# A change to a kernel

A Trainium2 kernel in raw Bass. Each change is traced through the code before it is run; then its result is given, and at the end why.

## The inputs

From the reference program:

~~~python
D_MODEL = 1024
BATCH = 1
SEQ = 256
DEPTH = 2
HEAD_DIM = 64
N_HEADS = D_MODEL // HEAD_DIM
A_HEADS = 4
B_HEADS = 6
C_HEADS = N_HEADS - A_HEADS - B_HEADS
A_WIDTH = A_HEADS * HEAD_DIM
B_WIDTH = B_HEADS * HEAD_DIM
C_WIDTH = C_HEADS * HEAD_DIM
A_QK_DIM = HEAD_DIM // 2
ROPE_THETA = 500000.0
ROPE_FRACTION = 4
DILATED_BRANCHES = ((128, 1), (512, 4), (2048, 16))
DENSE_Q_BLOCK = 128
MOBA_BLOCK = 256
MOBA_TOP_K = 3
MOBA_Q_CHUNK = 16
MEM_LEN = 256
MEM_HEADS = 4
MEM_HEAD_DIM = 64
MEM_WIDTH = MEM_HEADS * MEM_HEAD_DIM
D_FF = 2816
NORM_EPS = 1e-6
NEG_INF = -1e30
POS_OFFSET_MAX = 4096
kernel_name = "hymba_style_diff_dilated_moba_macaron"
_drawn_inputs = setup_inputs
def setup_inputs(seed: int = 0) -> dict:
    key = jax.random.key(seed)
    ks = iter(jax.random.split(key, 40))
    L, D, F = DEPTH, D_MODEL, D_FF
    def nrm(shape, fan_in):
        return jax.random.normal(next(ks), shape, jnp.float32) * fan_in ** -0.5
    def gain(shape):
        return 1.0 + 0.01 * jax.random.normal(next(ks), shape, jnp.float32)
    x = jax.random.normal(next(ks), (BATCH, SEQ, D), jnp.float32)
    mem = jax.random.normal(next(ks), (BATCH, MEM_LEN, D), jnp.float32)
    positions = (jnp.arange(SEQ, dtype=jnp.int32)[None, :]
                 + jax.random.randint(next(ks), (BATCH, 1), 0, POS_OFFSET_MAX, dtype=jnp.int32))
    return {
        "x": x,
        "mem": mem,
        "positions": positions,
        "ffn1_norm": gain((L, D)),
        "ffn1_w_gate": nrm((L, D, F), D),
        "ffn1_w_up": nrm((L, D, F), D),
        "ffn1_w_down": nrm((L, F, D), F),
        "mix_norm": gain((L, D)),
        "w_in": nrm((L, D, 3 * D), D),
        "w_out": nrm((L, D, D), D),
        "diff_lambda_q1": 0.1 * jax.random.normal(next(ks), (L, A_QK_DIM), jnp.float32),
        "diff_lambda_k1": 0.1 * jax.random.normal(next(ks), (L, A_QK_DIM), jnp.float32),
        "diff_lambda_q2": 0.1 * jax.random.normal(next(ks), (L, A_QK_DIM), jnp.float32),
        "diff_lambda_k2": 0.1 * jax.random.normal(next(ks), (L, A_QK_DIM), jnp.float32),
        "diff_subln": gain((L, HEAD_DIM)),
        "memq_norm": gain((L, D)),
        "memkv_norm": gain((L, D)),
        "mem_w_q": nrm((L, D, MEM_WIDTH), D),
        "mem_w_kv": nrm((L, D, 2 * MEM_WIDTH), D),
        "mem_w_o": nrm((L, MEM_WIDTH, D), MEM_WIDTH),
        "ffn2_norm": gain((L, D)),
        "ffn2_w_gate": nrm((L, D, F), D),
        "ffn2_w_up": nrm((L, D, F), D),
        "ffn2_w_down": nrm((L, F, D), F),
        "final_norm": gain((D,)),
    }
def setup_inputs(seed=0):
    import zlib
    import numpy as np
    out = dict(_drawn_inputs(seed))
    spreads = {}
    factors = {'ffn1_norm': 8.0,
     'mix_norm': 5.772,
     'diff_subln': 34.508,
     'memq_norm': 8.0,
     'memkv_norm': 8.0,
     'ffn2_norm': 8.0,
     'final_norm': 32.618}
    for name, (base, spread) in spreads.items():
        noise = np.random.default_rng([zlib.crc32(name.encode()), seed]).standard_normal(out[name].shape)
        drawn = base * np.exp(spread * noise) if base else spread * noise
        out[name] = __import__('jax').numpy.asarray(drawn.astype(out[name].dtype))
    for name, factor in factors.items():
        out[name] = (out[name] * factor).astype(out[name].dtype)
    return out
~~~

## The kernel

This version passes the check below. Parts that the changes do not touch are left out, as marked.

~~~python
import math
from contextlib import ExitStack
import numpy as np
import concourse.bass as bass
from concourse import mybir
F32 = mybir.dt.float32
F32R = mybir.dt.float32r
BF16 = mybir.dt.bfloat16
I32 = mybir.dt.int32
ALU = mybir.AluOpType
ACT = mybir.ActivationFunctionType
AX = mybir.AxisListType
P = 128
D = 1024
SEQ = 256
MEM = 256
DEPTH = 2
FF = 2816
HD = 64
A_HEADS, B_HEADS, C_HEADS = 4, 6, 6
A_MAP = HD // 2
MEM_HEADS = 4
# ... lines 23 to 27 left out
TT = SEQ // P
KC = D // P
PIECE = 1024
RING = 6
RAW = 3
STEPS = FF // 256
HALF = 512
AQ, AK, AV = 0, 256, 512
BQ, BK, BV = 768, 1152, 1536
CQ, CK, CV = 1920, 2304, 2688
BLOCKS = 3 * D // HALF
PLACES = 6
P_FFN = 6 * STEPS
P_MID = 40
P_FFN2 = P_FFN + P_MID
P_LAYER = P_FFN2 + P_FFN
# ... lines 44 to 51 stand in the diff
N_PARAMS = 1 + TT + 4 + 1
N_GAINS = 5
K_CAUSAL, K_DILATED, K_ZERO, K_ID, K_ONE, K_FREQ = 0, 384, 768, 1024, 1152, 1280
K_COLS = K_FREQ + NF
def shape_constants():
    out = np.zeros((P, K_COLS), np.float32)
    for tile, first, keys in ((0, 0, 128), (1, 128, 256)):
        delta = (tile * P + np.arange(P))[:, None] - np.arange(keys)[None, :]
        count = np.zeros(delta.shape)
# ... lines 61 to 63 left out
        out[:, K_DILATED + first:K_DILATED + first + keys] = np.where(
            count > 0, math.sqrt(HD) * np.log(np.maximum(count, 1)), NEG)
    out[:, K_ID:K_ID + P] = np.eye(P)
    out[:, K_ONE:K_ONE + P] = 1.0
    theta = np.float32(ROPE_THETA)
    for at, rot in ((0, ROT), (ROT // 2, ROT_A)):
# ... lines 70 to 93 stand in the diff
        heads = heads_of(group)
        for i in range(len(heads) + 3):
            out = []
            if i < len(heads):
                out.append(("scores", heads[i]))
            if 0 <= i - 2 < len(heads):
# ... lines 100 to 107 stand in the diff
    def put(*parts):
        for x in parts:
            ev.extend(x if isinstance(x, list) else [x])
    def gain(*chunks):
        return [("mem_gain", kc) for kc in chunks]
    def qk(*pairs):
        return [("turn_qk", p) for p in pairs]
# ... lines 115 to 118 left out
    else:
        put(("in", (1, 1)), ("in", (1, 2)), ("in", (1, 3)), ("in", (2, 0)))
    put(("store_in", 1), ("rotate", "a"), gain(0, 1), ("in", (2, 1)), gain(2, 3), ("in", (2, 2)), qk(0, 1),
        gain(4, 5), ("in", (2, 3)), next(a), gain(6, 7), ("in", (3, 0)), ("store_in", 2), next(a))
    for j in range(1, 4):
# ... lines 124 to 146 stand in the diff
        heads, part = {}, []
# ... lines 148 to 163 stand in the diff
                count[what] += 1
            part.append((what, arg, n))
        assert piece == layer * P_LAYER + P_FFN2
        layers.append(part)
    return layers, count
def decoder_trunk(nc, t, constants, out):
    layers, count = number_events()
    with ExitStack() as ctx:
        def sb(name, shape, dt=F32):
            return ctx.enter_context(nc.sbuf_tensor(name, shape, dt))
        def sem(name):
            return ctx.enter_context(nc.semaphore(name))
# ... lines 176 to 179 left out
        c_hi = sb("c_hi", [P, KC, SEQ], F32R)
        c_lo = sb("c_lo", [P, KC, SEQ], F32R)
# ... lines 182 to 184 left out
        mem_k = sb("mem_k", [P, 2, MEM])
        mem_q = sb("mem_q", [P, 2, SEQ])
        mem_v = sb("mem_v", [P, TT, MEM_HEADS * HD])
        qkv = sb("qkv", [P, TT, 3 * D])
        qk_cols = sb("qk_cols", [P, 16, SEQ])
        mixed = sb("mixed", [P, TT, D])
        x_in = qkv[:, :, 0:D]
        mem_rows = qkv[:, :, 2 * D:3 * D]
        out_rows = qkv[:, :, 0:D]
        squares = mixed[:, :, :].rearrange("p t (k n) -> p (t k) n", n=SEQ)
# ... lines 195 to 202 stand in the diff
        rot_1 = sb("rot_1", [P, TT, 2 * B_HEADS * ROT])
        rot_2 = sb("rot_2", [P, TT, 2 * B_HEADS * ROT])
        gate = sb("gate", [P, HALF])
# ... lines 206 to 218 left out
        lam = sb("lam", [P, 4, DEPTH, 2])
# ... lines 220 to 224 left out
        sin_h = sb("sin_h", [P, TT, ROT])
        cos_a = sb("cos_a", [P, TT, ROT_A])
        sin_a = sb("sin_a", [P, TT, ROT_A])
# ... lines 228 to 234 stand in the diff
        gains_loaded = sem("gains_loaded")
        x_loaded = [sem(f"x_loaded{i}") for i in range(2)]
        mem_loaded = sem("mem_loaded")
# ... lines 238 to 240 left out
        pieces_used = sem("pieces_used")
# ... lines 242 to 266 left out
        mixed_turned = sem("mixed_turned")
        cols_rounded = sem("cols_rounded")
        cols_split = sem("cols_split")
# ... lines 270 to 275 left out
        rows0_stored = sem("rows0_stored")
        rows1_stored = sem("rows1_stored")
# ... lines 278 to 280 left out
        mem_k_stored = sem("mem_k_stored")
        mem_v_stored = sem("mem_v_stored")
        mem_q_stored = sem("mem_q_stored")
# ... lines 284 to 290 stand in the diff
        mixed_stored = sem("mixed_stored")
        final_loaded = sem("final_loaded")
        out_turned = sem("out_turned")
# ... lines 294 to 297 left out
        def raw(view):
            return view.bitcast(F32)
        def gain_col(layer, which, kc):
            at = (which * DEPTH + layer) * KC + kc
# ... lines 302 to 309 left out
        def last_piece(layer, what, arg):
            return next(n["piece"] for w, a, n in layers[layer] if w == what and a == arg) + 1
        def end_piece(stage):
            layer, which = stage // STAGES, stage % STAGES
            if which == 2:
                return last_piece(layer, "out", KC - 1)
            return layer * P_LAYER + (0, P_FFN, None, P_FFN2)[which]
        def ready_quarter(stage, p):
            if stage == 0:
                return x_turned, p + 1
# ... lines 320 to 325 stand in the diff
            return gain_rows[at:at + DEPTH * KC, :], t[name].rearrange("l (k p) -> (l k) p", p=P)
        owner = {n["map"] + j: n["head"] for part in layers for what, arg, n in part
                 if what == "scores" for j in range(len(arg.maps))}
        place_free = {m: owner[m - PLACES] + 1 for m in owner if m >= PLACES}
        n_heads = count["head"]
        block = ctx.enter_context(nc.Block())
        @block.sync
        def _(sp):
            def load_piece(n, i, source):
                slot = n % RAW
                if n >= RAW:
                    sp.wait_ge(pieces_split, n - RAW + 1 + RING * i)
                sp.dma_start(w_raw[:, slot, :].rearrange("p (k n) -> p k n", n=source.shape[-1]),
                             source).then_inc(weights_loaded[slot], 16)
# ... lines 340 to 391 left out
            sp.wait_ge(applied, n_heads)
# ... lines 393 to 400 left out
        def _(pool):
            count = [0]
            def link(ins):
                count[0] += 1
                ins.then_inc(pool_done, 1)
                pool.wait_ge(pool_done, count[0])
            def load(to, source, signal=params_loaded):
                pool.dma_start(to, source).then_inc(signal, 16)
# ... lines 409 to 418 left out
            def add_squares(stage):
                for p in range(4):
                    pool.wait_ge(x_squared, 4 * stage + p + 1)
                    pool.tensor_tensor(squares[:, 2 * p, :], squares[:, 2 * p, :], squares[:, 2 * p + 1, :],
                                       ALU.add).then_inc(squares_added, 1)
            for layer in range(DEPTH):
                add_squares(STAGES * layer)
                add_squares(STAGES * layer + 1)
                for what, arg, n in layers[layer]:
# ... lines 428 to 431 left out
                    first, heads, wide, rot, cos, sin, blocks = {
# ... lines 433 to 437 left out
                    pool.wait_ge(rows0_stored, layer * BLOCKS + blocks)
                    pool.wait_ge(rows1_stored, layer * BLOCKS + blocks)
# ... lines 440 to 455 left out
        def _(act):
            def prepare(n, i=0, start=False):
                if isinstance(n, int) and not RING <= n < PIECES and not (n < RING and start):
                    return
                slot = n % RING
                act.wait_ge(weights_loaded[n % RAW], 16 * (n // RAW + 1) + 16 * (RING // RAW) * i)
                if n >= RING:
                    act.wait_ge(pieces_used, n - RING + 1 + RING * i)
                act.activation(w_hi[:, slot, :], w_raw[:, n % RAW, :], ACT.Copy).then_inc(pieces_rounded, 1)
# ... lines 465 to 467 left out
            def columns(stage):
                for p in range(4):
                    act.wait_ge(x_updated, 4 * stage + p + 1)
                    if stage < LAST_STAGE:
                        for kc in (2 * p, 2 * p + 1):
                            act.activation(c_hi[:, kc, :], x_cols[:, kc, :], ACT.Copy,
                                           scale=stage_gain(stage, kc)).then_inc(cols_rounded, 1)
# ... lines 475 to 478 left out
            def ffn(f):
# ... lines 480 to 484 left out
                def round_hidden(s, i=0, used=None, to=h_hi):
                    act.wait_ge(hidden_ready, s + 1 + i)
                    if used is not None:
                        act.wait_ge(pieces_used, used + RING * i)
                    act.activation(to[:, :], hidden[:, :], ACT.Copy).then_inc(hidden_rounded, 1)
                ahead(base - 2, 4)
                act.wait_ge(rms_spread, f + 1)
                act.activation(rms_cols[:, :], bank[6][:, 0:SEQ], ACT.Copy).then_inc(rms_cols_ready, 1)
# ... lines 493 to 507 left out
            def middle(layer):
                done = layer * P_LAYER + P_FFN - 2
                for what, arg, n in layers[layer]:
# ... lines 511 to 513 left out
                    if what == "store_in":
                        b = arg
                        act.wait_ge(rms_ready, STAGES * layer + 2)
                        act.wait_ge(pieces_used, last_piece(layer, "in", (b, 3)))
                        act.activation(qkv[:, 0, b * HALF:(b + 1) * HALF], bank[(2 * b) % 4][:, :], ACT.Copy,
                                       scale=rms[:, 3, 0:1]).then_inc(rows0_stored, 1)
                    elif what == "store_k":
                        act.wait_ge(pieces_used, last_piece(layer, "mem_k", 1))
                        act.activation(mem_k[:, :, :], bank[MEM_K][:, :].rearrange("p (k n) -> p k n", k=2),
                                       ACT.Copy).then_inc(mem_k_stored, 1)
                    elif what == "store_q":
                        act.wait_ge(pieces_used, last_piece(layer, "mem_q", 1))
                        act.activation(mem_q[:, :, :], bank[MEM_Q][:, :].rearrange("p (k n) -> p k n", k=2),
                                       ACT.Copy).then_inc(mem_q_stored, 1)
                    elif what == "tables":
# ... lines 529 to 531 left out
                        act.activation(lam[:, 1, :, :], lam[:, 0, :, :], ACT.Exp).then_inc(lambdas_exp, 1)
# ... lines 533 to 538 left out
                    elif what == "turn_mem":
                        act.wait_ge(mem_turned, arg + 1)
                        act.activation(mem_cols[:, 2 * arg:2 * arg + 2, :],
                                       bank[4 + arg % 2][:, :].rearrange("p (k n) -> p k n", k=2),
                                       ACT.Copy).then_inc(mem_cols_ready, 1)
                    elif what == "mem_gain":
                        if arg == 0:
                            act.wait_ge(mem_cols_ready, 4)
                        act.activation(m_hi[:, arg, :], mem_cols[:, arg, :], ACT.Copy,
                                       scale=gain_col(layer, 3, arg)).then_inc(mem_rounded, 1)
                    elif what == "turn_qk":
                        act.wait_ge(qk_turned, n["turn_qk"] + 1)
                        act.activation(qk_cols[:, 2 * arg:2 * arg + 2, :],
# ... lines 552 to 562 stand in the diff
                        for j in range(len(arg.maps)):
                            m = n["map"] + j
                            wide = (128, 256) if arg.group != "m" else (256, 256)
                            act.wait_ge(masked, m + 1)
# ... lines 567 to 575 stand in the diff
                            last.then_inc(exped, 1)
            act.dma_start(const[:, K_ID:K_COLS], constants[:, K_ID:K_COLS]).then_inc(identity_loaded, 16)
            for which in range(2, 5):
                act.dma_start(*gain_load(which)).then_inc(gains_loaded, 16)
            act.wait_ge(gains_turned, 1)
            act.activation(gains[:, :], bank[7][:, 0:10 * KC], ACT.Copy).then_inc(gains_ready, 1)
# ... lines 582 to 596 left out
            for half in range(2):
                at = slice(half * HALF, (half + 1) * HALF)
# ... lines 599 to 601 left out
        def _(dve):
            count = [0]
            def link(ins):
                count[0] += 1
                ins.then_inc(vector_done, 1)
                dve.wait_ge(vector_done, count[0])
            def prepare(n, i=0, start=False):
                if isinstance(n, int) and not RING <= n < PIECES and not (n < RING and start):
                    return
                slot = n % RING
                dve.wait_ge(pieces_rounded, n + 1 + RING * i)
                dve.tensor_tensor(w_lo[:, slot, :], w_raw[:, n % RAW, :], raw(w_hi[:, slot, :]),
                                  ALU.subtract).then_inc(pieces_split, 1)
# ... lines 615 to 633 left out
            def spread(f):
                dve.tensor_scalar(diag[:, 0, :], ident, rms[:, 3, 0:1], None, ALU.mult)
                dve.tensor_scalar(diag[:, 1, :], ident, rms[:, 3, 1:2], None, ALU.mult).then_inc(diag_ready, 1)
            def residual(stage, first=None):
                for p in range(5):
                    if p < 4:
# ... lines 640 to 642 left out
                        if stage:
                            dve.tensor_tensor(x, b, x, ALU.add).then_inc(x_updated, 1)
                        else:
                            dve.tensor_copy(x, b).then_inc(x_updated, 1)
                    if p and first is not None:
# ... lines 648 to 651 left out
                        for k in (2 * q, 2 * q + 1):
                            dve.wait_ge(cols_rounded, first + k + 1)
                            dve.scalar_tensor_tensor(c_lo[:, k, :], x_cols[:, k, :], stage_gain(stage, k),
                                                     raw(c_hi[:, k, :]), ALU.mult,
                                                     ALU.subtract).then_inc(cols_split, 1)
                        if stage == 0 and q < RAW:
                            prepare(q, start=True)
            def ffn(f):
                base = ffn_piece(f)
                s0 = f * STEPS
                def scale_gate(s, used, i=0):
                    dve.wait_ge(pieces_used, used + RING * i)
                    dve.tensor_tensor(gate[:, :].rearrange("p (c n) -> p c n", c=2),
                                      bank[GATE][:, :].rearrange("p (c n) -> p c n", c=2),
                                      rms_cols[:, :].unsqueeze(1).broadcast_to([P, 2, SEQ]),
                                      ALU.mult).then_inc(gates_scaled, 1)
                def multiply(s, used, i=0):
                    dve.wait_ge(gates_active, s + 1 + i)
                    dve.scalar_tensor_tensor(gate[:, :].rearrange("p (c n) -> p c n", c=2),
                                             gate[:, :].rearrange("p (c n) -> p c n", c=2), 0.5,
                                             rms_cols[:, :].unsqueeze(1).broadcast_to([P, 2, SEQ]),
                                             ALU.mult, ALU.mult).then_inc(gates_weighted, 1)
                    dve.wait_ge(pieces_used, used + RING * i)
                    dve.wait_ge(gates_weighted, s + 1 + i)
                    dve.tensor_tensor(hidden[:, :], bank[UP][:, :], gate[:, :], ALU.mult).then_inc(hidden_ready, 1)
                def split_hidden(s, i=0, hi=h_hi, lo=h_lo):
                    dve.wait_ge(hidden_rounded, s + 1 + i)
                    dve.tensor_tensor(lo[:, :], hidden[:, :], raw(hi[:, :]),
                                      ALU.subtract).then_inc(hidden_split, 1)
# ... lines 681 to 698 left out
                scale_gate(s0 + STEPS - 1, n + 2)
                ahead(n, 3)
                multiply(s0 + STEPS - 1, n + 4)
# ... lines 702 to 708 stand in the diff
                link(dve.tensor_reduce(rms_a[:, 0, :], sq_a[:, :, :, :].rearrange("p t h d -> p (t h) d"),
                                       AX.X, ALU.add))
                rsqrt(rms_a[:, 3, :], rms_a[:, 0, :], rms_a[:, 0, :], rms_a[:, 2, :], HD, None)
                flat = out_a[:, :, :, :].rearrange("p t h d -> p (t h) d")
                factor = rms_a[:, 3, :].unsqueeze(2).broadcast_to([P, TT * A_HEADS, HD])
                link(dve.tensor_tensor(flat, flat, factor, ALU.mult))
                g = subln[:, layer, :].unsqueeze(1).broadcast_to([P, A_HEADS, HD])
                for tt in range(TT):
                    last = dve.tensor_tensor(mixed[:, tt, 0:A_HEADS * HD].rearrange("p (h d) -> p h d", d=HD),
                                             out_a[:, tt, :, :], g, ALU.mult)
                last.then_inc(mixed_stored, 1)
            def middle(layer):
                done = layer * P_LAYER + P_FFN - 2
                for what, arg, n in layers[layer]:
# ... lines 723 to 725 left out
                    if what == "store_in":
                        b = arg
                        dve.wait_ge(pieces_used, last_piece(layer, "in", (b, 3)))
                        dve.tensor_scalar(qkv[:, 1, b * HALF:(b + 1) * HALF], bank[(2 * b + 1) % 4][:, :],
                                          rms[:, 3, 1:2], None, ALU.mult).then_inc(rows1_stored, 1)
                    elif what == "store_v":
                        dve.wait_ge(pieces_used, last_piece(layer, "mem_v", 1))
                        dve.tensor_copy(mem_v[:, :, :], bank[MEM_V][:, :].rearrange("p (k n) -> p k n", k=2))\
                           .then_inc(mem_v_stored, 1)
# ... lines 735 to 745 left out
                    elif what == "mem_gain":
                        dve.wait_ge(mem_rounded, layer * KC + arg + 1)
                        dve.scalar_tensor_tensor(m_lo[:, arg, :], mem_cols[:, arg, :], gain_col(layer, 3, arg),
                                                 raw(m_hi[:, arg, :]), ALU.mult, ALU.subtract).then_inc(mem_split, 1)
                    elif what == "norm":
                        norm(STAGES * layer + arg)
                        if arg == 2:
                            link(dve.tensor_scalar(rms_scaled[:, :], rms[:, 3, :], -HD ** -0.5, None, ALU.mult))
# ... lines 754 to 765 stand in the diff
                            dve.wait_ge(scored, m + 1)
                            if m >= PLACES:
                                dve.wait_ge(probs_turned, place_free[m])
                            wide = (128, 256) if arg.group != "m" else (256, 256)
                            at = 0
                            for tt in range(TT):
                                if arg.group == "m":
                                    mask, scale = const[:, K_ZERO:K_ZERO + 256], rms_scaled[:, tt:tt + 1]
                                else:
                                    mask = const[:, arg.mask + at:arg.mask + at + wide[tt]]
# ... lines 776 to 781 left out
                    elif what == "turn":
                        h = n["head"]
                        dve.wait_ge(probs_turned, h + 1)
                        if h >= 2:
# ... lines 786 to 819 stand in the diff
                freq = const[:, K_FREQ:K_FREQ + NF]
                for tt in range(TT):
                    for part in range(2):
                        last = dve.tensor_scalar(angle[:, 0, part, tt, :], freq, pos_f[:, tt:tt + 1], None, ALU.mult)
# ... lines 824 to 879 left out
            for half in range(2):
                dve.wait_ge(out_turned, half + 1)
                at = slice(half * HALF, (half + 1) * HALF)
# ... lines 883 to 888 left out
            for half in range(2):
                at = slice(half * HALF, (half + 1) * HALF)
                dve.tensor_scalar(out_rows[:, 1, at], out_rows[:, 1, at], rms[:, 3, 1:2], None,
                                  ALU.mult).then_inc(out1_ready, 1)
        @block.tensor
        def _(pe):
            reader = {}
            def claim(b):
                if b in reader:
                    pe.wait_ge(*reader[b])
# ... lines 899 to 907 left out
            def signal(ins, c, closing):
                if c == KC - 1:
                    ins.then_inc(pieces_used, 1)
# ... lines 911 to 924 left out
            def ffn(f, cols_at):
                base = ffn_piece(f)
                s0 = f * STEPS
                def columns(n, b, i=0, wait_cols=False, halves=(0, 1)):
                    for half in halves:
                        slot = (n + half) % RING
                        pe.wait_ge(pieces_split, n + half + 1 + RING * i)
                        for k in range(4):
                            kc = 4 * half + k
                            if wait_cols:
                                pe.wait_ge(cols_split, cols_at + kc + 1)
                            for fc in range(2):
                                at = k * 256 + fc * P
# ... lines 938 to 940 left out
                        last.then_inc(pieces_used, 1)
                def down(n, s, first, final, i=0, hi=h_hi, lo=h_lo):
# ... lines 943 to 946 left out
                    for half in range(2):
                        slot = (n + half) % RING
                        pe.wait_ge(pieces_split, n + half + 1 + RING * i)
                        for c in range(KC):
                            at = c % 2 * SEQ
# ... lines 952 to 983 left out
            def half_product(n, half, b, lhs, rhs, ready):
# ... lines 985 to 991 left out
                last.then_inc(pieces_used, 1)
            def full_product(n, kc, first, final):
                pe.wait_ge(pieces_split, n + 1)
                for c in range(KC):
                    if first and c % 2 == 0:
                        claim(c // 2)
                    at = c % 2 * SEQ
# ... lines 999 to 1001 left out
            def middle(layer):
                c0 = layer * T_LAYER
                for what, arg, n in layers[layer]:
                    if what == "in":
# ... lines 1006 to 1008 left out
                        for k in range(2):
                            if b == 0:
                                pe.wait_ge(cols_split, c0 + T_MIX + 2 * j + k + 1)
# ... lines 1012 to 1017 left out
                        last.then_inc(pieces_used, 1)
# ... lines 1019 to 1023 left out
                    elif what == "turn_mem":
# ... lines 1025 to 1027 left out
                        for k in range(2):
                            for tt in range(TT):
                                at = k * 256 + tt * P
# ... lines 1031 to 1034 left out
                    elif what == "mem_k":
                        slot = n["piece"] % RING
                        if arg == 0:
                            claim(MEM_K)
                        half_product(n["piece"], arg, MEM_K, lambda k, kc, j: w(slot, k * 256 + j * P, k * 256 + (j + 1) * P),
                                     lambda k, kc, j: (m_hi[:, kc, :], m_lo[:, kc, :]),
                                     lambda kc: (mem_split, layer * KC + kc + 1))
                        reader[MEM_K] = (mem_k_stored, layer + 1)
# ... lines 1043 to 1054 stand in the diff
                            claim(MEM_Q)
                        half_product(n["piece"], arg, MEM_Q, lambda k, kc, j: w(slot, k * 256 + j * P, k * 256 + (j + 1) * P),
                                     lambda k, kc, j: col(kc, 0, SEQ),
# ... lines 1058 to 1081 stand in the diff
                        claim(b)
                        for k in range(2):
                            blk = 2 * arg + k
                            first = blk * P if blk < 4 else (BQ + (blk - 4) * P if blk < 10 else CQ + (blk - 10) * P)
                            for tt in range(TT):
                                at = k * 256 + tt * P
# ... lines 1088 to 1090 left out
                    elif what == "scores":
# ... lines 1092 to 1095 left out
                        elif not mem:
                            pe.wait_ge(qk_stored, layer * 8 + max(kb for _, kb, _, _ in arg.maps) // 2 + 1)
                        for j, (qb, kb, p0, ps) in enumerate(arg.maps):
# ... lines 1099 to 1101 left out
                            at = 0
                            for tt in range(TT):
                                keys = 256 if mem else (tt + 1) * P
                                q, k = (mem_q, mem_k) if mem else (qk_cols, qk_cols)
                                last = pe.matmul(bank[b][:, at:at + keys], q[p0:p0 + ps, qb, tt * P:(tt + 1) * P],
                                                 k[p0:p0 + ps, kb, 0:keys], start=True, stop=True)
                                at += keys
                            last.then_inc(scored, 1)
# ... lines 1110 to 1149 stand in the diff
                    pe.wait_ge(gains_loaded, 16 * N_GAINS)
                    pe.transpose(bank[7][:, 0:10 * KC], gain_rows[:, :], const[0:10 * KC, K_ID:K_ID + 10 * KC])\
                      .then_inc(gains_turned, 1)
                    reader[7] = (gains_ready, 1)
                pe.wait_ge(x_loaded[p // 2], 16)
                for k in range(2):
                    for tt in range(TT):
                        at = k * 256 + tt * P
# ... lines 1158 to 1184 left out
def kernel(**inputs):
# ... lines 1186 to 1189 left out
    def add(name, a):
# ... lines 1191 to 1199 left out
~~~

## The check

Each version is built for the chip and then run in the instruction-level simulator with its race detector on. The run must end, and the outputs must be finite and agree with the reference within bounds. A version can fail by a data race, a semaphore race, a deadlock, NaN or inf, wrong values, a read of memory that it has not written, or a refusal by the build. The simulator fills memory that was never written with NaN and refuses most reads of bytes that still belong to an earlier tile.

## Change 1, to the kernel above

~~~diff
--- before.py
+++ after.py
@@ -44,8 +44,6 @@
 PIECES = DEPTH * P_LAYER
 STAGES = 4
 LAST_STAGE = STAGES * DEPTH
-MIXED_PAIRS = 5
-BATCHES = 6
 T_FFN1, T_MIX, T_OUT, T_MQ, T_MO, T_FFN2, T_LAYER = 0, 8, 16, 24, 32, 34, 42
 ROT, ROT_A = HD // 4, A_MAP // 4
 NF = ROT // 2 + ROT_A // 2
@@ -70,24 +68,24 @@
         out[:, K_FREQ + at:K_FREQ + at + rot // 2] = theta ** (-np.arange(0, rot, 2, dtype=np.float32) / np.float32(rot))
     return out
 class Head:
-    def __init__(self, group, h, maps, v_col, mask, batch, slot, last):
+    def __init__(self, group, h, maps, v_col, mask, chunk):
         self.group, self.h, self.maps, self.v_col, self.mask = group, h, maps, v_col, mask
-        self.batch, self.slot, self.last = batch, slot, last
+        self.chunk = chunk
 def heads_of(group):
     out = []
     if group == "a":
         for h in range(A_HEADS):
             maps = [((2 * h + j) // 4, 2 + (2 * h + j) // 4, 32 * ((2 * h + j) % 4), 32) for j in (0, 1)]
-            out.append(Head(group, h, maps, AV + h * HD, K_CAUSAL, 4, h, h == 3))
+            out.append(Head(group, h, maps, AV + h * HD, K_CAUSAL, h // 2))
     elif group in "bc":
         q0, k0, v0 = (4, 7, BV) if group == "b" else (10, 13, CV)
         mask = K_DILATED if group == "b" else K_CAUSAL
         for h in range(B_HEADS):
             out.append(Head(group, h, [(q0 + h // 2, k0 + h // 2, 64 * (h % 2), 64)],
-                            v0 + h * HD, mask, 3, h % 3, h % 3 == 2))
+                            v0 + h * HD, mask, (2 if group == "b" else 5) + h // 2))
     else:
         for h in range(MEM_HEADS):
-            out.append(Head(group, h, [(h // 2, h // 2, 64 * (h % 2), 64)], h * HD, K_ZERO, 4, h, h == 3))
+            out.append(Head(group, h, [(h // 2, h // 2, 64 * (h % 2), 64)], h * HD, K_ZERO, KC - 2 + h // 2))
     return out
 def middle_events(layer):
     def steps(group):
@@ -100,8 +98,10 @@
                 out.append(("turn", heads[i - 2]))
             if 0 <= i - 3 < len(heads):
                 out.append(("apply", heads[i - 3]))
-            if group == "a" and 0 <= i - 1 < len(heads):
-                out.append(("combine", heads[i - 1]))
+            if 0 <= i - 1 < len(heads):
+                out.append(("normalise", heads[i - 1]))
+            if group != "a" and 0 <= i - 3 < len(heads) and (i - 3) % 2:
+                out.append(("chunk", heads[i - 3]))
             yield out
     a, b, c, m = (steps(g) for g in "abcm")
     ev = []
@@ -124,23 +124,22 @@
         put(("in", (3, j)), next(a))
     put(("in", (4, 0)), ("store_in", 3), ("rotate", "b"), next(a), ("in", (4, 1)), next(a), ("in", (4, 2)), qk(2, 3),
         ("in", (4, 3)), next(b), ("in", (5, 0)), ("store_in", 4), qk(4), next(b))
-    for j in range(1, 4):
-        put(("in", (5, j)), next(b))
-    put(("mem_k", 0), ("store_in", 5), ("rotate", "c"), next(b), ("turn_mixed", 0), ("mem_k", 1), next(b), ("out", 0),
-        ("store_k", 0), next(b), ("out", 1), qk(5, 6), next(b), ("turn_mixed", 1), next(c), ("out", 2), qk(7),
-        next(c), ("out", 3), next(c), next(c), next(c), next(c), ("turn_mixed", 2), next(c), ("out", 4), next(c),
-        ("out", 5), next(c), ("turn_mixed", 3), ("out", 6), ("out", 7))
+    put(("in", (5, 1)), next(b), ("in", (5, 2)), next(b), ("in", (5, 3)), ("turn_mixed", 0), next(b))
+    put(("mem_k", 0), ("store_in", 5), ("rotate", "c"), next(b), ("mem_k", 1), next(b), ("out", 0),
+        ("store_k", 0), next(b), ("out", 1), qk(5, 6), next(b), ("out", 2), next(c), qk(7), ("out", 3), next(c),
+        next(c), next(c), ("out", 4), next(c), next(c), ("out", 5), next(c), next(c), next(c), ("out", 6),
+        ("out", 7))
     put(("residual", 2), ("mem_v", 0), ("mem_q", 0), ("norm", 2), ("mem_q", 1), ("store_q", 0), next(m),
         ("mem_v", 1), next(m), ("store_v", 0))
     for x in m:
         put(x)
-    put(("turn_mixed", 4), ("mem_o", 0), ("mem_o", 1))
+    put(("mem_o", 0), ("mem_o", 1))
     assert not list(a) + list(b) + list(c)
     return ev
 PIECE_EVENTS = ("in", "out", "mem_k", "mem_v", "mem_q", "mem_o")
-CLOSING = (("out", KC - 1), ("mem_o", 1))
+CLOSING = (("out", KC - 1), ("mem_o", 1), ("mem_q", 1))
 def number_events():
-    count = {"head": 0, "map": 0, "batch": 0, "turn_qk": 0, "turn_mixed": 0}
+    count = {"head": 0, "map": 0, "turn_qk": 0}
     layers = []
     for layer in range(DEPTH):
         piece = layer * P_LAYER + P_FFN
@@ -148,16 +147,15 @@
         events = middle_events(layer)
         for what, arg in events:
             if what == "scores":
-                heads[arg.group, arg.h] = {k: count[k] for k in ("head", "map", "batch")}
+                heads[arg.group, arg.h] = {k: count[k] for k in ("head", "map")}
                 count["head"] += 1
                 count["map"] += len(arg.maps)
-                count["batch"] += arg.last
         for what, arg in events:
             n = {}
             if what in PIECE_EVENTS:
                 n = {"piece": piece}
                 piece += 1
-            elif what in ("scores", "turn", "apply", "combine"):
+            elif what in ("scores", "turn", "apply", "normalise", "chunk"):
                 n = heads[arg.group, arg.h]
             elif what in count:
                 n = {what: count[what]}
@@ -195,8 +193,8 @@
         probs = sb("probs", [P, PLACES, HALF])
         probs_t = sb("probs_t", [P, 2, HALF])
         bias = sb("bias", [P, PLACES, TT])
-        sums = sb("sums", [P, 2, TT, 4, 2])
-        recips = sb("recips", [P, 2, TT, 4, 2])
+        sums = sb("sums", [P, PLACES, TT])
+        recips = sb("recips", [P, PLACES, TT])
         out_a = sb("out_a", [P, TT, A_HEADS, HD])
         sq_a = sb("sq_a", [P, TT, A_HEADS, HD])
         rms_a = sb("rms_a", [P, 4, TT * A_HEADS])
@@ -228,7 +226,7 @@
         ident = const[:, K_ID:K_ID + P]
         bank = [ctx.enter_context(nc.psum_tensor(f"bank{i}", [P, HALF], F32)) for i in range(8)]
         GATE, UP = 4, 5
-        MEM_K, MEM_V, MEM_Q = 1, 7, 0
+        MEM_K, MEM_V, MEM_Q, TURN_A = 1, 7, 0, 4
         OUT_BANKS = ((4, 5), (7, 0))
         params_loaded = sem("params_loaded")
         identity_loaded = sem("identity_loaded")
@@ -284,7 +282,7 @@
         scored = sem("scored")
         masked = sem("masked")
         exped = sem("exped")
-        combined = sem("combined")
+        normalised = sem("normalised")
         probs_turned = sem("probs_turned")
         probs_stored = sem("probs_stored")
         applied = sem("applied")
@@ -320,6 +318,10 @@
             if p < 3:
                 return quarter_done, 3 * (stage - 1) + p + 1
             return pieces_used, end_piece(stage)
+        result = bank[7][:, 0:SEQ]
+        def chunk_split(layer, arg):
+            first = T_MO - (KC - 2) if arg.group == "m" else T_OUT
+            return layer * T_LAYER + first + arg.chunk + 1
         def gain_load(which):
             name = ("ffn1_norm", "mix_norm", "memq_norm", "memkv_norm", "ffn2_norm")[which]
             at = which * DEPTH * KC
@@ -552,11 +554,13 @@
                                        bank[4 + n["turn_qk"] % 2][:, :].rearrange("p (k n) -> p k n", k=2),
                                        ACT.Copy).then_inc(qk_stored, 1)
                     elif what == "turn_mixed":
-                        act.wait_ge(mixed_turned, n["turn_mixed"] + 1)
-                        p = min(arg, 3)
-                        act.activation(c_hi[:, 2 * p:2 * p + 2, :],
-                                       bank[4 + n["turn_mixed"] % 2][:, :].rearrange("p (k n) -> p k n", k=2),
+                        act.wait_ge(mixed_turned, layer + 1)
+                        act.activation(c_hi[:, 0:2, :], bank[TURN_A][:, :].rearrange("p (k n) -> p k n", k=2),
                                        ACT.Copy).then_inc(cols_rounded, 2)
+                    elif what == "chunk":
+                        act.wait_ge(pieces_used, last_piece(layer, *(("mem_q", 1) if arg.group == "m" else ("in", (5, 3)))))
+                        act.wait_ge(applied, n["head"] + 1)
+                        act.activation(c_hi[:, arg.chunk, :], result, ACT.Copy).then_inc(cols_rounded, 1)
                     elif what == "residual":
                         columns(STAGES * layer + arg)
                     elif what == "scores":
@@ -567,9 +571,7 @@
                             at = 0
                             for tt in range(TT):
                                 view = probs[:, m % PLACES, at:at + wide[tt]]
-                                total = sums[:, n["batch"] % 2, tt, arg.slot, j:j + 1]
-                                if tt == 0 and j == 0 and arg.slot == 0 and n["batch"] >= 2:
-                                    act.wait_ge(mixed_stored, n["batch"] - 1)
+                                total = sums[:, m % PLACES, tt:tt + 1]
                                 last = act.activation(view, view, ACT.Exp, scale=-1.0,
                                                       bias=bias[:, m % PLACES, tt:tt + 1], accum_out=total)
                                 at += wide[tt]
@@ -702,7 +704,7 @@
                 ahead(n + 3, 1)
                 split_hidden(s0 + STEPS - 1, hi=last_hi, lo=last_lo)
                 ahead(n + 4, 2)
-            def finish_a(layer, n):
+            def finish_a(layer):
                 b = bank[7][:, :].rearrange("p (t h d) -> p t h d", t=TT, h=A_HEADS)
                 link(dve.tensor_copy(out_a[:, :, :, :], b))
                 link(dve.tensor_tensor(sq_a[:, :, :, :], out_a[:, :, :, :], out_a[:, :, :, :], ALU.mult))
@@ -754,12 +756,14 @@
                     elif what == "residual":
                         residual(STAGES * layer + arg, layer * T_LAYER + T_MQ)
                     elif what == "turn_mixed":
-                        first = layer * T_LAYER + (T_MO if arg == 4 else T_OUT + 2 * arg)
-                        dve.wait_ge(cols_rounded, first + 2)
-                        p = min(arg, 3)
-                        b = bank[4 + n["turn_mixed"] % 2][:, :].rearrange("p (k n) -> p k n", k=2)
-                        dve.tensor_tensor(c_lo[:, 2 * p:2 * p + 2, :], b, raw(c_hi[:, 2 * p:2 * p + 2, :]),
+                        dve.wait_ge(cols_rounded, layer * T_LAYER + T_OUT + 2)
+                        b = bank[TURN_A][:, :].rearrange("p (k n) -> p k n", k=2)
+                        dve.tensor_tensor(c_lo[:, 0:2, :], b, raw(c_hi[:, 0:2, :]),
                                           ALU.subtract).then_inc(cols_split, 2)
+                    elif what == "chunk":
+                        dve.wait_ge(cols_rounded, chunk_split(layer, arg))
+                        dve.tensor_tensor(c_lo[:, arg.chunk, :], result, raw(c_hi[:, arg.chunk, :]),
+                                          ALU.subtract).then_inc(cols_split, 1)
                     elif what == "scores":
                         for j in range(len(arg.maps)):
                             m = n["map"] + j
@@ -786,34 +790,31 @@
                             dve.wait_ge(applied, h - 1)
                         wide = 384 if arg.group != "m" else 512
                         dve.tensor_copy(probs_t[:, h % 2, 0:wide], bank[6][:, 0:wide]).then_inc(probs_stored, 1)
-                    elif what == "combine":
-                        combine(arg, n, layer)
-                    elif what == "apply" and arg.last:
+                    elif what == "normalise" and arg.group == "a":
+                        combine(n, layer)
+                    elif what == "normalise":
+                        normalise(arg, n)
+                    elif what == "apply" and arg.group == "a" and arg.h == A_HEADS - 1:
                         dve.wait_ge(applied, n["head"] + 1)
-                        if arg.group == "a":
-                            finish_a(layer, n)
-                            continue
-                        nh, half = arg.batch, n["batch"] % 2
-                        dve.wait_ge(exped, n["map"] + 1)
-                        link(dve.reciprocal(recips[:, half, :, 0:nh, 0], sums[:, half, :, 0:nh, 0]))
-                        first = {"b": 256, "c": 640, "m": 0}[arg.group] + (arg.h - nh + 1) * HD
-                        for tt in range(TT):
-                            last = dve.tensor_tensor(
-                                mixed[:, tt, first:first + nh * HD].rearrange("p (h d) -> p h d", d=HD),
-                                bank[7][:, tt * nh * HD:(tt + 1) * nh * HD].rearrange("p (h d) -> p h d", d=HD),
-                                recips[:, half, tt, 0:nh, 0].unsqueeze(2).broadcast_to([P, nh, HD]), ALU.mult)
-                        last.then_inc(mixed_stored, 1)
-            def combine(arg, n, layer):
-                m, half, s = n["map"], n["batch"] % 2, arg.slot
-                dve.wait_ge(exped, m + 2)
-                link(dve.reciprocal(recips[:, half, :, s, :], sums[:, half, :, s, :]))
-                link(dve.tensor_scalar(recips[:, half, :, s, 1], recips[:, half, :, s, 1], lam[:, 3, layer, 0:1],
-                                       None, ALU.mult))
-                for tt, (a, b) in enumerate(((0, 128), (128, 384))):
-                    p1, p2 = probs[:, m % PLACES, a:b], probs[:, (m + 1) % PLACES, a:b]
-                    link(dve.tensor_scalar(p2, p2, recips[:, half, tt, s, 1:2], None, ALU.mult))
-                    last = dve.scalar_tensor_tensor(p1, p1, recips[:, half, tt, s, 0:1], p2, ALU.mult, ALU.add)
-                last.then_inc(combined, 1)
+                        finish_a(layer)
+            def combine(n, layer):
+                a = n["map"] % PLACES
+                dve.wait_ge(exped, n["map"] + 2)
+                link(dve.reciprocal(recips[:, a:a + 2, :], sums[:, a:a + 2, :]))
+                link(dve.tensor_scalar(recips[:, a + 1, :], recips[:, a + 1, :], lam[:, 3, layer, 0:1], None, ALU.mult))
+                for tt, at in enumerate((slice(0, 128), slice(128, 384))):
+                    p1, p2 = probs[:, a, at], probs[:, a + 1, at]
+                    link(dve.tensor_scalar(p2, p2, recips[:, a + 1, tt:tt + 1], None, ALU.mult))
+                    last = dve.scalar_tensor_tensor(p1, p1, recips[:, a, tt:tt + 1], p2, ALU.mult, ALU.add)
+                last.then_inc(normalised, 1)
+            def normalise(arg, n):
+                a = n["map"] % PLACES
+                dve.wait_ge(exped, n["map"] + 1)
+                link(dve.reciprocal(recips[:, a, :], sums[:, a, :]))
+                split = 256 if arg.group == "m" else 128
+                for tt, at in enumerate((slice(0, split), slice(split, split + 256))):
+                    last = dve.tensor_scalar(probs[:, a, at], probs[:, a, at], recips[:, a, tt:tt + 1], None, ALU.mult)
+                last.then_inc(normalised, 1)
             def angles():
                 dve.wait_ge(params_loaded, 16 * N_PARAMS)
                 link(dve.tensor_copy(pos_f[:, :], pos[:, :]))
@@ -1043,12 +1044,12 @@
                     elif what == "mem_v":
                         slot = n["piece"] % RING
                         if arg == 0:
-                            claim(MEM_V)
+                            claim(7)
                         half_product(n["piece"], arg, MEM_V,
                                      lambda k, kc, j: (m_hi[:, kc, j * P:(j + 1) * P], m_lo[:, kc, j * P:(j + 1) * P]),
                                      lambda k, kc, j: w(slot, k * 256, (k + 1) * 256),
                                      lambda kc: (mem_split, layer * KC + kc + 1))
-                        reader[MEM_V] = (mem_v_stored, layer + 1)
+                        reader[7] = (mem_v_stored, layer + 1)
                     elif what == "mem_q":
                         slot = n["piece"] % RING
                         if arg == 0:
@@ -1058,24 +1059,22 @@
                                      lambda kc: (cols_split, c0 + T_MQ + kc + 1))
                         reader[MEM_Q] = (mem_q_stored, layer + 1)
                     elif what == "out":
-                        pe.wait_ge(cols_split, c0 + T_OUT + arg // 2 * 2 + 2)
+                        pe.wait_ge(cols_split, c0 + T_OUT + max(arg, 1) + 1)
                         full_product(n["piece"], arg, arg == 0, arg == KC - 1)
                     elif what == "mem_o":
-                        pe.wait_ge(cols_split, c0 + T_MO + 2)
+                        pe.wait_ge(cols_split, c0 + T_MO + arg + 1)
                         full_product(n["piece"], KC - 2 + arg, arg == 0, arg == 1)
                     elif what == "residual":
                         updates(STAGES * layer + arg)
                     elif what == "turn_mixed":
-                        b = 4 + n["turn_mixed"] % 2
-                        pe.wait_ge(mixed_stored, layer * BATCHES + (1, 3, 4, 5, 6)[arg])
-                        claim(b)
+                        pe.wait_ge(mixed_stored, layer + 1)
+                        claim(TURN_A)
                         for k in range(2):
-                            first = (2 * (arg % 4) + k) * P
                             for tt in range(TT):
                                 at = k * 256 + tt * P
-                                last = pe.transpose(bank[b][:, at:at + P], mixed[:, tt, first:first + P], ident)
+                                last = pe.transpose(bank[TURN_A][:, at:at + P], mixed[:, tt, k * P:(k + 1) * P], ident)
                         last.then_inc(mixed_turned, 1)
-                        reader[b] = (cols_split, c0 + (T_MO if arg == 4 else T_OUT + 2 * arg) + 2)
+                        reader[TURN_A] = (cols_split, c0 + T_OUT + 2)
                     elif what == "turn_qk":
                         pe.wait_ge(rotated, layer * 3 + {0: 1, 1: 1, 2: 2, 3: 2, 4: 2}.get(arg, 3))
                         b = 4 + n["turn_qk"] % 2
@@ -1110,40 +1109,49 @@
                             reader[b] = (masked, m + 1)
                     elif what == "turn":
                         h, m = n["head"], n["map"]
-                        if arg.group == "a":
-                            pe.wait_ge(combined, layer * A_HEADS + arg.h + 1)
-                        else:
-                            pe.wait_ge(exped, m + 1)
+                        pe.wait_ge(normalised, h + 1)
                         claim(6)
                         for k in range(4 if arg.group == "m" else 3):
-                            last = pe.transpose(bank[6][:, k * P:(k + 1) * P], probs[:, m % PLACES, k * P:(k + 1) * P], ident)
+                            to = k // 2 + 2 * (k % 2) if arg.group == "m" else k
+                            last = pe.transpose(bank[6][:, to * P:(to + 1) * P],
+                                                probs[:, m % PLACES, k * P:(k + 1) * P], ident)
                         last.then_inc(probs_turned, 1)
                         reader[6] = (probs_stored, h + 1)
                     elif what == "apply":
                         h = n["head"]
                         pe.wait_ge(probs_stored, h + 1)
-                        if arg.slot == 0:
-                            claim(7)
-                            if arg.group == "m":
-                                pe.wait_ge(mem_v_stored, layer + 1)
-                            else:
-                                stored = layer * BLOCKS + {"a": 2, "b": 4, "c": 6}[arg.group]
-                                pe.wait_ge(rows0_stored, stored)
-                                pe.wait_ge(rows1_stored, stored)
-                        for tt in range(TT):
-                            at = (tt * arg.batch + arg.slot) * HD
-                            if arg.group == "m":
-                                terms = [(2 * tt, 0), (2 * tt + 1, 1)]
-                            else:
+                        if arg.group == "m":
+                            pe.wait_ge(mem_v_stored, layer + 1)
+                        elif arg.h == 0:
+                            stored = layer * BLOCKS + {"a": 2, "b": 4, "c": 6}[arg.group]
+                            pe.wait_ge(rows0_stored, stored)
+                            pe.wait_ge(rows1_stored, stored)
+                        if arg.group == "a":
+                            if arg.h == 0:
+                                claim(7)
+                            for tt in range(TT):
+                                at = (tt * A_HEADS + arg.h) * HD
                                 terms = [(0, 0)] if tt == 0 else [(1, 0), (2, 1)]
-                            for k, (blk, vt) in enumerate(terms):
-                                v = mem_v if arg.group == "m" else qkv
-                                last = pe.matmul(bank[7][:, at:at + HD], probs_t[:, h % 2, blk * P:(blk + 1) * P],
-                                                 v[:, vt, arg.v_col:arg.v_col + HD],
-                                                 start=k == 0, stop=k == len(terms) - 1)
-                        last.then_inc(applied, 1)
-                        if arg.last:
-                            reader[7] = (mixed_stored, n["batch"] + 1)
+                                for k, (blk, vt) in enumerate(terms):
+                                    last = pe.matmul(bank[7][:, at:at + HD], probs_t[:, h % 2, blk * P:(blk + 1) * P],
+                                                     qkv[:, vt, arg.v_col:arg.v_col + HD],
+                                                     start=k == 0, stop=k == len(terms) - 1)
+                            last.then_inc(applied, 1)
+                            if arg.h == A_HEADS - 1:
+                                reader[7] = (mixed_stored, layer + 1)
+                        else:
+                            if arg.h % 2 == 0:
+                                claim(7)
+                            p0 = HD * (arg.h % 2)
+                            to = result[p0:p0 + HD, :]
+                            v = mem_v if arg.group == "m" else qkv
+                            pe.matmul(to, v[:, 0, arg.v_col:arg.v_col + HD], probs_t[:, h % 2, 0:SEQ],
+                                      start=True, stop=False, skip_group_check=True)
+                            late = 0 if arg.group == "m" else P
+                            pe.matmul(to[:, late:SEQ], v[:, 1, arg.v_col:arg.v_col + HD],
+                                      probs_t[:, h % 2, SEQ:2 * SEQ - late],
+                                      start=False, stop=True, skip_group_check=True).then_inc(applied, 1)
+                            reader[7] = (cols_split, chunk_split(layer, arg))
             pe.wait_ge(identity_loaded, 16)
             for p in range(4):
                 if p == 2:
~~~

### Trace

1. Hunks in order.
 - Constants `MIXED_PAIRS` and `BATCHES` go. `Head` loses batch/slot/last and gains `chunk`.
 - `middle_events`: `normalise` replaces `combine` and `chunk` is added. `turn_mixed` runs once, after `("in", (5, 3))`, and `out` is re-spaced.
 - `CLOSING` gains `("mem_q", 1)`. The batch counts go.
 - `sums`/`recips` become `[P, 6, TT]`, indexed by map place.
 - `TURN_A` = bank 4; `combined` becomes `normalised`; `result` = bank 7 columns 0:256; `chunk_split` is new.
 - ACT: `turn_mixed` writes `c_hi` 0:2, and `chunk` writes `c_hi[:, chunk]`. The `mixed_stored` wait goes.
 - DVE: matching `c_lo` writes, `combine`/`normalise` per head, `finish_a` alone signals `mixed_stored`.
 - PE: new waits for `out`, `mem_o`, `turn`, a reordered m transpose, and a transposed apply for b, c, m.

2. Generators. Group a has 4+3 = 7 steps: 2+3+2 calls of `next(a)`. Group b has 9: 2 in the unchanged put, 3 in the next, 4 after `mem_k`. Group c has 9: after out 2 (1), after out 3 (2, 3, 4), after out 4 (5, 6), after out 5 (7, 8, 9). The assert is met, and each group drains before the next starts, so head numbers and `normalise` order agree.

3. Are the chunks made before they are needed? A chunk is emitted at step indices 4, 6, 8 (heads 1, 3, 5). The fifth `next(b)` is right after `("turn_mixed", 0)`, so ACT counts T_OUT+2 first, then chunk 2 gives T_OUT+3, matching `chunk_split` = T_OUT+2+1. Chunk 4 comes at the ninth b step, before out 1. Chunk 5 comes at c call 5, before out 5. Chunks 6 and 7 come at calls 7 and 9, before out 6 and 7. `out` waits T_OUT+`max(arg, 1)`+1: 2, 2, 3, ..., 8. For m, first = T_MO−6, so chunks 6 and 7 give T_MO+1 and T_MO+2, which `mem_o` awaits. All counts line up.

4. Overwriting `c_hi`/`c_lo` while `in` products read them? `turn_mixed` on ACT waits `mixed_turned`, raised by PE transposes issued behind in (5,3); the Trainium skill's TensorE page says matmuls complete in program order. `chunk` waits `last_piece(layer, "in", (5, 3))`, or mem_q 1 for m. DVE writes `c_lo` only after `cols_rounded`. `columns(2)` rewrites chunks 0 to 5 from within out 7, which reads only chunk 7, and the last two after it, through `x_updated`. Ordered.

5. Bank 7. Group a: claim at h 0, reader `(mixed_stored, layer + 1)`; one increment per layer now, by `finish_a`. b0 claims that. For b2 the claim waits `cols_split` of chunk 2, emitted one step earlier; DVE increments it after its own read and after ACT's. Head 1 does not claim, but it writes partitions 64–127 and nothing reads before `applied` of head 1, on which ACT waits (`n["head"] + 1`, the odd head). `mem_v` claims 7 against the last c chunk; m head 0 claims against `mem_v_stored`, and its apply comes at m step 3, after `store_v` is listed. ACT and DVE reads are separated by `cols_rounded`. No overlap found.

6. Accumulation bits. Even head: start over partitions 0–63, columns 0:256; second matmul start=False on columns 128:256 (b, c) or 0:256 (m). The odd head's start covers partitions 64–127. The PSUM page gives clearing per bank and written quadrant, so head 0's quadrants 0 and 1 are untouched, and its sum is already complete in any case. The later matmul finds its bits set and adds. Output starts at 0 or 64, legal column positions.

7. Operand layout. b, c: transposed blocks are 0 = (query tile 0, keys 0), 1 = (1, keys 0), 2 = (1, keys 1). `probs_t` 0:256 is all queries on keys 0; 256:384 is query tile 1 on keys 1, and `2 * P` .. with late = 128 the slice is 256:384 into result 128:256. m: k = 0, 1, 2, 3 goes to 0, 2, 1, 3, so 0:256 holds keys 0 and 256:512 holds keys 1, with late = 0. Group a keeps order and its old apply. v is the stationary operand [128, 64], giving [64, 256], head dimension on partitions, as a chunk wants: head parity 0 or 1 at partitions 0 or 64.

8. Does dropping ACT's wait on `mixed_stored` expose `sums`? Map m+6 is exponentiated after `masked`, and DVE's mask waits `probs_turned` at `place_free[m]`; that turn waited `normalised`, which follows the reciprocal of the old sums. Map 6 (head 3) waits `probs_turned` ≥ 1, from step 2 while the mask is in step 3. Closed.

9. `combine` slots: a's maps start at 0 in layer 0 and at 24 in layer 1 (8+6+6+4), so a = 0, 2, 4, 0 and a+1 ≤ 5. `exped` ≥ map+2 covers both. The reciprocal and lambda product are linked before use. `normalise` splits 128/384 or 256/512 match the widths of `probs`. Scalars are `[P, 1]`; the final operation carries the increment, and the VectorE queue is FIFO with its earlier write ahead.

10. Deadlock? Head h: scores at step h, normalise at h+1, turn at h+2, apply at h+3. DVE's `turn` needs `probs_turned` of a head it normalised one step before. PE's `turn` awaits the same. DVE's `applied` ≥ h−1 refers to head h−2, applied one step before. PE's bank 7 claim refers to a chunk one step before. PE's `turn_mixed` needs `finish_a`, in a's seventh step, long before. These waits point to the same event or to earlier ones in the event list.

11. Bank 4: `claim(TURN_A)` takes the scores/turn_qk reader, then sets `(cols_split, c0 + T_OUT + 2)`, reached by the DVE `turn_mixed` event before later scores. `MEM_V` = 7, so `claim(7)` is the same bank.

12. `mixed` shares bytes with `squares`. The transposes of `mixed` precede out 0 on PE, and squares of stage 2 follow out 6 via `x_updated`. Only columns 0:256 are read, and `finish_a` writes all of them for both tiles.

13. What about `CLOSING`? Its uses are in left-out lines (probably the weight preparation); their effect with `("mem_q", 1)` cannot be read. The counts in `last_piece` do not depend on it. The scores banks are left out too.

14. New operands: the `c_lo` subtraction has one PSUM input and one SBUF input; ACT reads PSUM and writes SBUF. `sums` plus `recips` shrink from 32 to 24 floats per partition.

15. Forecast: no fault is expected in the printed lines. The riskiest access is ACT's and DVE's read of `result` against the next pair's start matmul, closed by `reader[7] = (cols_split, chunk_split(layer, arg))`. The remaining doubt is the hidden use of `CLOSING`.

Verdict before the run: it passes the check (chance of passing: 83 in 100).

### Result

The version passed the check.

## Why change 1 passed

A near version deadlocked:

~~~text
DeadlockException: Deadlock detected!
simulate(): machine quiescent with 32 timeline(s) still parked — deadlock:
  core 0 I-181: parked on SemWait { wait: SyncWait { sync_type: semaphore, id: 110, ant_name: Some("pieces_split"), wait_mode: sem_ge_imm, wait_value: Some(96), wait_reg: None }, receive_overhead_ns: 0 }
  core 0 I-2257: parked on SemWait { wait: SyncWait { sync_type: semaphore, id: 138, ant_name: Some("cols_rounded"), wait_mode: sem_ge_imm, wait_value: Some(19), wait_reg: None }, receive_overhead_ns: 7 }
[cut]
~~~

From that version to this one:

~~~diff
--- before.py
+++ after.py
@@ -125,7 +125,6 @@
     put(("in", (4, 0)), ("store_in", 3), ("rotate", "b"), next(a), ("in", (4, 1)), next(a), ("in", (4, 2)), qk(2, 3),
         ("in", (4, 3)), next(b), ("in", (5, 0)), ("store_in", 4), qk(4), next(b))
-    for j in range(1, 4):
-        put(("in", (5, j)), next(b))
-    put(("mem_k", 0), ("store_in", 5), ("rotate", "c"), next(b), ("turn_mixed", 0), ("mem_k", 1), next(b), ("out", 0),
+    put(("in", (5, 1)), next(b), ("in", (5, 2)), next(b), ("in", (5, 3)), ("turn_mixed", 0), next(b))
+    put(("mem_k", 0), ("store_in", 5), ("rotate", "c"), next(b), ("mem_k", 1), next(b), ("out", 0),
         ("store_k", 0), next(b), ("out", 1), qk(5, 6), next(b), ("out", 2), next(c), qk(7), ("out", 3), next(c),
         next(c), next(c), ("out", 4), next(c), next(c), ("out", 5), next(c), next(c), next(c), ("out", 6),
~~~

`chunk_split` fixes the counter value each chunk waits for, so the event list must have `turn_mixed` counted without needing work that sits behind DVE's chunk 2 wait. `("in", (5, 3)), ("turn_mixed", 0), next(b)` does that: `cols_rounded` goes 16, 18, 19, and DVE's chunk 2 wait, 16+2+1 = 19, is met. The rule comes from the code: each engine walks the list in order, and a wait must not need an increment that sits behind work waiting on it.

In the near version the fifth `next(b)` followed `("in", (5, 3))`, and `turn_mixed` came after the sixth. ACT's chunk 2 then brings `cols_rounded` only to 17, and DVE parks at 19. The missing 2 belong to ACT's `turn_mixed`, behind the exps of head 5, which wait for `masked`, an increment that the parked DVE owes. PE's `turn_mixed` also sits behind head 2's `claim(7)`, which needs `cols_split` at 19 from the same parked DVE.

The message prints `cols_rounded` with 19; in the printed code only chunk 2 of layer 0 waits for that value. The wait on `pieces_split` at 96 (I-181) is likely a weight load held up behind this. The printed part of the message does not name the engines.

On a chip. No chip run of this version is shown, and a pass in the simulator leaves that open.

The trace in hindsight. Step 3 decided it: "The fifth `next(b)` is right after `("turn_mixed", 0)`" and the count T_OUT+3 are exactly what the near version broke. Step 10 adds that the waits it names point to the same event or back in the list.

Step 3 is false in "Chunk 4 comes at the ninth b step, before out 1": the ninth b step follows out 1 and `qk(5, 6)`, and precedes out 2. Out 4 still finds its chunk ready.

Step 14 is false in "shrink from 32 to 24 floats per partition": `sums` and `recips` held 32 each, 64 together, and now hold 12 each, 24 together.

Step 13 guessed at the use of `CLOSING` in left-out lines, and step 11 rested on the unseen bank choice of scores; the pass settles both for the simulator.

To carry over. When several event kinds share one counter and some waits use fixed values, check that the event list issues the increments in the order those values assume, and that no missing increment sits behind work of the engine that is waiting.
